# A change to a kernel

A Trainium2 kernel in raw Bass for eight cores. Each change is traced through the code before it is run; then its result is given, and at the end why.

## The inputs

From the reference program:

~~~python
D_MODEL = 2048
BATCH = 2
SEQ = 4096
DEPTH = 1
GLA_HEADS = 4
GLA_DK = D_MODEL // (2 * GLA_HEADS)
GLA_DV = D_MODEL // GLA_HEADS
GLA_RANK = 16
GLA_TAU = 16.0
GLA_CHUNK = 64
FOX_HEADS = 8
FOX_DH = 128
FOX_BLOCK = 128
D_FF = 5632
CONV_W = 3
PLE_DIM = 256
LN_EPS = 1e-5
RMS_EPS = 1e-6
ALPHA = (2 * DEPTH) ** 0.25
BETA = (8 * DEPTH) ** -0.25
GLA_QK = GLA_HEADS * GLA_DK
GLA_V = GLA_HEADS * GLA_DV
FOX_W = FOX_HEADS * FOX_DH
SPLITS = (GLA_QK, GLA_QK, GLA_V, GLA_V, GLA_RANK,
          FOX_W, FOX_W, FOX_W, FOX_HEADS,
          D_MODEL, D_MODEL)
N_IN = sum(SPLITS)
def setup_inputs(seed: int = 0) -> dict:
    key = jax.random.key(seed)
    ks = jax.random.split(key, 24)
    f32 = jnp.float32
    def nrm(k, shape, scale):
        return jax.random.normal(k, shape, f32) * scale
    L = DEPTH
    return {
        "x": nrm(ks[0], (BATCH, SEQ, D_MODEL), 1.0),
        "p": nrm(ks[1], (DEPTH, BATCH, SEQ, PLE_DIM), 1.0),
        "w_in": nrm(ks[2], (L, D_MODEL, N_IN), D_MODEL ** -0.5),
        "w_gla_lr": nrm(ks[3], (L, GLA_RANK, GLA_QK), GLA_RANK ** -0.5),
        "b_gla_lr": nrm(ks[4], (L, GLA_QK), 0.1),
        "gla_norm_g": 1.0 + nrm(ks[5], (L, GLA_DV), 0.02),
        "b_forget": jax.random.uniform(ks[6], (L, FOX_HEADS), f32, 1.0, 5.0),
        "w_branch_gla": nrm(ks[7], (L, GLA_V, D_MODEL), GLA_V ** -0.5),
        "w_branch_fox": nrm(ks[8], (L, FOX_W, D_MODEL), FOX_W ** -0.5),
        "w_out": nrm(ks[9], (L, D_MODEL, D_MODEL), BETA * D_MODEL ** -0.5),
        "ln1_g": 1.0 + nrm(ks[10], (L, D_MODEL), 0.02),
        "ln1_b": nrm(ks[11], (L, D_MODEL), 0.02),
        "w_gate": nrm(ks[12], (L, D_MODEL, D_FF), D_MODEL ** -0.5),
        "w_up": nrm(ks[13], (L, D_MODEL, D_FF), D_MODEL ** -0.5),
        "conv_w": nrm(ks[14], (L, CONV_W, D_FF), CONV_W ** -0.5),
        "conv_b": nrm(ks[15], (L, D_FF), 0.02),
        "w_down": nrm(ks[16], (L, D_FF, D_MODEL), BETA * D_FF ** -0.5),
        "ln2_g": 1.0 + nrm(ks[17], (L, D_MODEL), 0.02),
        "ln2_b": nrm(ks[18], (L, D_MODEL), 0.02),
        "w_ple_gate": nrm(ks[19], (L, D_MODEL, D_MODEL), D_MODEL ** -0.5),
        "w_ple_proj": nrm(ks[20], (L, PLE_DIM, D_MODEL), BETA * PLE_DIM ** -0.5),
    }
~~~

## The kernel

This version passes the check below. Parts that the changes do not touch are left out, as marked.

~~~python
import numpy as np
import concourse.bass as bass
import concourse.mybir as mybir
from concourse.bass_utils import run_bass_kernel_spmd
F32 = mybir.dt.float32
BF16 = mybir.dt.bfloat16
AF = mybir.ActivationFunctionType
ALU = mybir.AluOpType
D = 2048
S_LEN = 4096
NWIN = 4098
NOWN = 1026
# ... lines 13 to 19 left out
DC = 16
# ... lines 21 to 25 left out
C_GQ, C_GK, C_GV, C_GR, C_GLR = 0, 1024, 2048, 4096, 6144
C_FQ, C_FK, C_FV, C_FF, C_MA, C_MB = 6160, 7184, 8208, 9232, 9240, 11288
FOX_TILES = [(512 * k, 512) for k in range(6)] + [(OWN0 + 342 * k, 342) for k in range(3)]
NRT = OWN0 // 512
# ... lines 30 to 45 left out
    def up(self, name, *key, by=1):
        s = self.get(name)
        self.now[name] += by
        self.value[name, key] = self.now[name]
        return s, by
    def on(self, name, *key):
        return self.get(name), self.counted.get((name, key), 1)
# ... lines 53 to 58 left out
class Ring:
    def __init__(self, banks):
        self.banks, self.n, self.freed = banks, 0, {}
    def take(self):
        bank = self.banks[self.n % len(self.banks)]
        self.n += 1
        return bank, self.freed.pop(bank, None)
    def freed_by(self, bank, *signal):
        self.freed[bank] = signal
def emit(nc, F):
    def din(name, shape, dt=F32):
        return nc.dram_tensor(name, list(shape), dt, kind="ExternalInput").ap()
# ... lines 71 to 76 left out
    x512 = din("x512", [6, 128, DC * 512])
    x342 = din("x342", [3, 128, DC * 342])
    xr = din("xr", [NRT, 128, DC * 512])
    xtok = din("xtok", [NXC, 128, NPRE * 256])
    reset_own_d = din("reset_own", [128, NOWN])
    w_fox = din("w_fox", [4, 3, 128, DC * 256])
# ... lines 83 to 89 stand in the diff
    blr_d = din("blr", [128, 8])
    gn_d = din("gn", [128, 4])
    bf_d = din("bfor", [128, 8])
    w_bg = din("w_branch_gla", [DC, 128, D])
    w_bf = din("w_branch_fox", [DC, 128, 1024])
    w_out = din("w_out", [DC, 128, D])
# ... lines 96 to 109 left out
    def panel(tile, kc):
        return tile.rearrange("p (k n) -> p k n", k=kc)
    NA_BYTES = 212736
    arena = nc.alloc_sbuf_tensor("arena", [128, NA_BYTES // 4], F32)
    top = [0]
    def sb(shape, dt, at=None):
        n = 1
        for s_ in shape[1:]:
            n *= s_
        nbytes = n * (2 if dt == BF16 else 4)
        off = (top[0] if at is None else at) + 31
        off = off // 32 * 32
        assert off + nbytes <= NA_BYTES, (off, nbytes)
        top[0] = off + nbytes
        v = arena[0:shape[0], off // 4:(off + nbytes) // 4]
        if dt == BF16:
            v = v.bitcast(BF16)
        if len(shape) == 3:
            v = v.rearrange("p (a b) -> p a b", a=shape[1])
        elif len(shape) == 4:
            v = v.rearrange("p (a b c) -> p a b c", a=shape[1], b=shape[2])
        return v
    psum = nc.alloc_psum_tensor("psum", [128, 8 * 512], F32)[:, :]
    ps = [psum[:, 512 * i:512 * i + 512] for i in range(8)]
    pairs = [psum[:, 1024 * i:1024 * i + 1024].rearrange("p (a n) -> p a n", a=2) for i in range(2)]
    bank_of = {}
    ident = sb([128, 128], BF16)
# ... lines 137 to 145 left out
    nblr = sb([128, 8], F32)
# ... lines 147 to 151 left out
    wlr = sb([32, 1024], BF16)
    WG16 = sb([128, DC, 16], BF16)
    ones33 = sb([128, NBLK], F32)
    assert top[0] <= 12288
    C0, C1, CEPS_LN, CEPS_RMS = (cst[:, i:i + 1] for i in range(4))
    OFF_XT = 12288
    OFF_OFT = OFF_XT + 32832
    OFF_OGT = OFF_OFT + 16416
    OFF_LOCAL = OFF_OGT + 32832
    XT = sb([128, DC, NOWN], BF16, at=OFF_XT)
    OFT = sb([128, 8, NOWN], BF16, at=OFF_OFT)
    OGT = sb([128, 16, NOWN], BF16, at=OFF_OGT)
    XTF = [XT.rearrange("p a b -> p (a b)")[:, i * DC * 512:(i + 1) * DC * 512].rearrange("p (a b) -> p a b", a=DC)
           for i in range(2)]
    KT = [sb([128, 2, NWIN], BF16, at=OFF_OGT + 16392 * k) for k in range(2)]
    VA = [sb([128, NBLK, 2, 130], BF16, at=OFF_LOCAL if k == 0 else None) for k in range(2)]
    QT = [sb([128, 2, NOWN], BF16) for _ in range(2)]
# ... lines 169 to 178 left out
    TMP = [sb([128, 1026], F32) for _ in range(2)]
    OP = sb([128, 3, 130], F32)
    RD = sb([128, 4], F32)
    ON = [sb([128, 3, 128], BF16) for _ in range(2)]
    t8 = sb([128, 32], F32)
    OFF_WF = top[0]
# ... lines 185 to 201 stand in the diff
    KHt = sb([128, NQ, 256], BF16)
    Vh = sb([128, NQ, 512], BF16)
    Lb = [sb([128, NOWN], F32) for _ in range(2)]
    Bb = [sb([128, NOWN], F32) for _ in range(2)]
# ... lines 206 to 268 left out
    n_it = len(items)
# ... lines 270 to 282 left out
    def fox_groups(g):
        for ti, (t0, n) in enumerate(FOX_TILES):
            nb = len(tile_blks(t0, n))
            yield from (("k", ti, h) for h in range(2))
            yield from (("v", ti, tb) for tb in range(nb))
            if g == 0:
                yield "ff", ti, 0
            if t0 >= OWN0:
                yield from (("q", ti, h) for h in range(2))
# ... lines 292 to 297 stand in the diff
        alone = 6 if g == 1 else 0
        cols = [0] * alone + [256 if what == "v" else FOX_TILES[ti][1] for what, ti, k in todo[alone:]]
        done = 0
        def step(kk):
            yield ("att", kk)
            if kk == 2 and g >= 2:
                yield ("turn", g - 2)
        for j, p in enumerate(todo):
            if g == 0 and p == ("ff", 0, 0):
                yield ("consts",)
            for dc in range(DC):
                upto = (sum(cols[:j]) * DC + cols[j] * dc) * n_steps // (sum(cols) * DC) if sum(cols) else 0
                for kk in range(done, upto):
                    yield from step(kk)
                done = max(done, upto)
# ... lines 313 to 327 stand in the diff
    panel_end = {}
    for h in range(4):
# ... lines 330 to 333 left out
    for grp in range(2):
# ... lines 335 to 367 left out
    def barrier(e, me, k):
        e.drain().then_inc(*F.up("end_" + me, k))
        for other in ("pe", "act", "dve", "pool", "sp"):
            if other != me:
                e.wait_ge(*F.on("end_" + other, k))
    def pe_program(pe):
        ring = Ring([6, 7])
# ... lines 375 to 390 left out
        ring = Ring([0, 1, 2])
        turned = Ring([6, 7])
# ... lines 393 to 458 left out
        for h in range(4):
# ... lines 460 to 486 left out
            for half in range(2):
                w = WPG[bufno["r%d" % half, h]]
                pe.wait_ge(*F.on("wg_in%d" % bufno["r%d" % half, h], "r%d" % half, h))
                for v2 in range(2):
                    for ai, (a, n) in enumerate(tiles3):
# ... lines 492 to 494 left out
                        step = vc * 3 + ai
# ... lines 496 to 500 left out
        ring = Ring([0, 1, 2, 3, 4, 5])
        ring.n = (max(bank_of["gr", 3, 3, 2], 0) + 1) % 6
        ring.freed = pending | {3: ("gla_dve", "os", 3, NQ - 1), 4: ("gla_dve", "state", 3, NQ - 2, 0), 5: ("gla_dve", "state", 3, NQ - 2, 1)}
# ... lines 504 to 521 left out
        ring = Ring(list(range(8)))
# ... lines 523 to 539 left out
        def up(grp, fl, ai):
            w, (a, n) = wp4(("up", grp, fl), DC), ttiles(NREAL)[ai]
            if ai == 0:
                panel_ready(("up", grp, fl))
            project(("up", grp, fl, ai), ("out_up", grp, fl, ai), 128, n, lambda dc: w[:, dc, :],
                    lambda dc: X1b[:, dc, HALO + a:HALO + a + n], DC)
        for grp in range(2):
            first = 0
            if grp == 0:
# ... lines 549 to 558 left out
                first = 2
# ... lines 560 to 589 left out
        for k, (dch, ai) in enumerate(ple_order):
            if k >= 4:
                ple_proj(dch, ai)
            ple_gate(dch, ai)
            if k == 0:
                pe_sums(pe, ring, 2, 1, SACC2[:, 512:1024], QACC2[:, 512:1024], "ln_dve")
        barrier(pe, "pe", 6)
# ... lines 597 to 602 stand in the diff
                elif what == "cum":
                    pe.wait_ge(*F.on("lf", 8))
                    for k, m in enumerate((tri, ones)):
                        pe.matmul(ps[k][:, 0:NBLK * 8], lhsT=m, rhs=LF.rearrange("p b h -> p (b h)"), start=True, stop=True).then_inc(
# ... lines 607 to 612 stand in the diff
                    pe_fox_attend(pe, slots, g - 1, args[0])
    def pe_fox_project(pe, project, ring, g, what, ti, k, part):
        t0, n = FOX_TILES[ti]
        (xb, X), (wk, wv, wq) = fox_x(g, ti), WF[g % 2]
# ... lines 617 to 650 left out
    def pe_fox_attend(pe, slots, g, kk):
        K, V, Q = KT[g % 2], VA[g % 2], QT[g % 2]
# ... lines 653 to 680 left out
        if kk >= 2:
# ... lines 682 to 684 left out
            first, last = it == first_it[kind, h, t], it == last_it[kind, h, t]
# ... lines 686 to 706 left out
            m.then_inc(*F.up("pv", g, it))
# ... lines 708 to 710 left out
    def pe_fox_turn(pe, slots, g, h, t):
        slot, busy = slots.take()
# ... lines 713 to 716 left out
        for i in range(3):
            m = pe.transpose(pairs[slot][:, 0, i * 57:i * 57 + 57].bitcast(BF16), ON[(h * 3 + t) % 2][0:QB, i, :], ident[0:QB, 0:QB])
        m.then_inc(*F.up("grp", "ot", g, h, t))
# ... lines 720 to 771 stand in the diff
            pe.wait_ge(*F.on("xk_in%d" % (xc % 3), xc))
            for k in range(4):
                bank, busy = ring.take()
# ... lines 775 to 777 left out
                for b in range(NPRE):
                    m = pe.matmul(ps[bank], lhsT=XK[xc % 3][:, b, k // 2 * 128:k // 2 * 128 + 128], rhs=KH[:, b, k % 2 * 512:k % 2 * 512 + 512],
                                  start=(b == 0), stop=(b == NPRE - 1))
                m.then_inc(*F.up("pre_pe", "pm", xc, k))
# ... lines 782 to 787 stand in the diff
            bank_of["ln", which, what, ai] = bank
            if busy:
                pe.wait_ge(*F.on(*busy))
            pe.wait_ge(*F.on(by, what + "acc", which, ai, down_last[-1] if which == 2 and ai else DC - 1))
# ... lines 792 to 794 left out
    def act_program(act):
        for g in range(5):
            for what, *args in fox_order(g):
                if what == "proj":
                    if args[3] == DC - 1:
                        act_fox_project(act, g, *args[:3])
                elif what == "consts":
# ... lines 802 to 807 stand in the diff
            act.wait_ge(*F.on("grp", "glr", ai))
            if ai == 0:
                act.wait_ge(*F.on("glr0"))
            act.copy(out=GLR[0:16, a:a + n], in_=ps[bank_of["glr", ai]][0:16, 0:n]).then_inc(*F.up("gla_act", "glr", ai))
# ... lines 812 to 814 left out
        for h in range(4):
# ... lines 816 to 819 left out
            for tb in range(NQ):
                if tb in (1, 4) and h < 3:
                    act_decays(act, h + 1, tb // 4)
                if tb % 2:
                    act.wait_ge(*F.on("grp", "gv", h, 1, tb))
                    act.copy(out=Vh[0:QB, tb, 256:512], in_=ps[bank_of["gv", h, 1, tb]][0:QB, 0:256]).then_inc(*F.up("gla_act", "v", h, 1, tb))
# ... lines 826 to 828 left out
                act.copy(out=KHt[0:QB, tb, :], in_=ps[bank_of["kt", h, tb]][0:QB, 0:128].bitcast(BF16)).then_inc(*F.up("gla_act", "kt", h, tb))
            act_state(act, h, 0)
            for vc in range(4):
                for ai, (a, n) in enumerate(tiles3):
                    step = vc * 3 + ai
# ... lines 834 to 836 left out
                    act.activation(out=SG[:, vc, a:a + n], in_=ps[bank_of["gr", h, vc, ai]][:, 0:n], func=AF.Silu, scale=1.0,
                                   bias=C0).then_inc(*F.up("gla_act", "sg", h, vc, ai))
# ... lines 839 to 873 left out
        for grp in range(2):
# ... lines 875 to 901 left out
        for k, (dch, ai) in enumerate(ple_order):
            act.wait_ge(*F.on("ln_act", "x2", ai, dch))
            act.activation(out=R2[:, dch, ai * 512:ai * 512 + 512], in_=R2[:, dch, ai * 512:ai * 512 + 512], func=AF.Identity,
                           scale=ln2g[:, dch:dch + 1], bias=ln2b[:, dch:dch + 1]).then_inc(*F.up("ln_act", "x2f", k))
# ... lines 906 to 963 left out
    def act_softplus(act, h):
        for kc in range(2):
            for ai, (a, n) in enumerate(tiles3):
# ... lines 967 to 969 left out
                act.activation(out=Lb[kc][:, a:a + n], in_=ps[bank_of["z", h, kc, ai]][:, 0:n], func=AF.Exp, scale=-1.0,
                               bias=nblr[:, h * 2 + kc:h * 2 + kc + 1]).then_inc(*F.up("gla_act", "z", h, kc, ai))
            act.wait_ge(*F.on("gla_act", "z", h, kc, 2))
            act.activation(out=Lb[kc], in_=Lb[kc], func=AF.Ln, scale=1.0, bias=C1).then_inc(*F.up("gla_act", "lsp", h, kc))
    def act_decays(act, h, kc):
        act.wait_ge(*F.on("gla_dve", "bcum", h, kc))
        act.activation(out=EBL[:, h % 2, kc, 0:NQ], in_=Bb[kc].rearrange("p (b t) -> p b t", t=QB)[:, :, QB - 1], func=AF.Exp,
                       scale=-1.0 / 16, bias=C0).then_inc(*F.up("gla_act", "ebl", h, kc))
# ... lines 978 to 980 left out
    def act_state(act, h, tb):
# ... lines 982 to 990 left out
        act.copy(out=Sbf[tb % 2], in_=Sst).then_inc(*F.up("gla_act", "sbf", h, tb))
    def act_squares(act, h, tb):
# ... lines 993 to 995 left out
        act.activation(out=JUNK[0:QB], in_=OS[0:QB, tb, :], func=AF.Square, scale=1.0, bias=C0[0:QB], accum_out=SS[0:QB, tb:tb + 1]).then_inc(
            *F.up("gla_act", "ss", h, tb))
    def act_norm_out(act, h):
        act.wait_ge(*F.on("gla_act", "ss", h, NQ - 1))
        act.activation(out=RS[0:QB, 0:NQ], in_=SS[0:QB, 0:NQ], func=AF.Ln, scale=1.0 / 512, bias=CEPS_RMS[0:QB]).then_inc(*F.up("gla_act", "lnss", h))
        act.wait_ge(*F.on("gla_act", "lnss", h))
        act.activation(out=RS[0:QB, 0:NQ], in_=RS[0:QB, 0:NQ], func=AF.Exp, scale=-0.5, bias=C0[0:QB]).then_inc(*F.up("gla_act", "rs", h))
        act.wait_ge(*F.on("gla_act", "rs", h))
        for tb in range(NQ):
            if tb >= 2:
                act.wait_ge(*F.on("gla_pe", "t", h, tb - 2))
# ... lines 1007 to 1036 stand in the diff
        act.wait_ge(*F.on("ln_act", "lnvar", which, ai))
        act.activation(out=RS, in_=RS, func=AF.Exp, scale=-0.5, bias=C0).then_inc(*F.up("ln_act", "rstd", which, ai))
    def act_affine1(act, ai, dch):
        a, n = ttiles(NOWN)[ai]
        act.wait_ge(*F.on("ln_dve", "xn", 1, ai, dch))
        act.activation(out=X1b[:, dch, a:a + n], in_=R1[:, dch, a:a + n], func=AF.Identity, scale=ln1g[:, dch:dch + 1],
                       bias=ln1b[:, dch:dch + 1]).then_inc(*F.up("ln_act", "x1", ai, dch))
    def act_affine2(act, ai, dch):
        act.wait_ge(*F.on("ln_dve", "xn", 2, ai, dch))
        act.activation(out=X2b[:, dch, HALO + ai * 512:HALO + ai * 512 + 512], in_=R2[:, dch, ai * 512:ai * 512 + 512], func=AF.Identity,
                       scale=ln2g[:, dch:dch + 1], bias=ln2b[:, dch:dch + 1]).then_inc(*F.up("ln_act", "x2", ai, dch))
    def dve_program(dve):
        dve.memset(wlr[:], 0.0).then_inc(*F.up("wlr0"))
        dve.memset(ones[:], 1.0)
        dve.memset(ones33[:], 1.0)
        for i, v in enumerate((0.0, 1.0, 1e-5, 1e-6)):
# ... lines 1053 to 1058 stand in the diff
                dve.memset(VA[g % 2][:, :, :, 128:130], 1.0).then_inc(*F.up("va1", g))
            for what, *args in fox_order(g):
                if what == "proj":
                    if args[3] == DC - 1:
                        dve_fox_project(dve, g, *args[:3])
                elif what == "cum":
                    dve_fox_sums(dve)
                elif what == "consts":
                    dve.wait_ge(*F.on("consts_sp"))
                    dve.tensor_scalar(out=nblr[:], in0=nblr[:], scalar1=-1.0, scalar2=None, op0=ALU.mult)
# ... lines 1069 to 1079 stand in the diff
            for kc in range(2):
                for ai, (a, n) in enumerate(tiles3):
                    step = kc * 6 + ai * 2
                    dve.wait_ge(*F.on("grp", "gk", h, kc, ai))
                    dve.wait_ge(*F.on("gla_act", "en", h, kc))
                    if step == 0 and h:
                        dve.wait_ge(*F.on("gla_pe", "a", h - 1, NQ - 1))
                    dve.tensor_tensor(out=KNT[:, kc, a:a + n], in0=ps[bank_of["gk", h, kc, ai]][:, 0:n], in1=Lb[kc][:, a:a + n], op=ALU.mult).then_inc(
# ... lines 1088 to 1094 left out
                    dve.scalar_tensor_tensor(out=QPT[:, kc, a:a + n], in0=ps[bank_of["gq", h, kc, ai]][:, 0:n], scalar=256.0 ** -0.5,
                                             in1=Bb[kc][:, a:a + n], op0=ALU.mult, op1=ALU.mult).then_inc(*F.up("gla_dve", "qhat", h, kc, ai))
# ... lines 1097 to 1179 left out
        for grp in range(2):
# ... lines 1181 to 1212 left out
                    dve.tensor_tensor(out=HB[:, fl, a:a + n], in0=ps[bank_of["up", grp, fl, ai]][:, 0:n], in1=GE[:, a:a + n], op=ALU.mult).then_inc(
                        *F.up("out_up", grp, fl, ai))
# ... lines 1215 to 1247 left out
        for k, (dch, ai) in enumerate(ple_order):
# ... lines 1249 to 1254 left out
            dve.tensor_tensor(out=YO[k % 4], in0=ps[bank_of["pp", dch, ai]], in1=SGT[k % 2], op=ALU.mult).then_inc(*F.up("out_pp", k))
            dve.wait_ge(*F.on("out_pp", k))
            dve.wait_ge(*F.on("ln_act", "x2f", k))
            dve.tensor_tensor(out=YO[k % 4], in0=YO[k % 4], in1=R2[:, dch, ai * 512:ai * 512 + 512], op=ALU.add).then_inc(*F.up("yo", k))
            if k == 0:
                dve_stats(dve, 2, 1, 512, MU2, RS2)
        barrier(dve, "dve", 6)
    def dve_sums(dve, h, kc):
# ... lines 1263 to 1265 left out
        dve.tensor_tensor_scan(out=Bb[kc], data0=reset_own, data1=Lb[kc], initial=0.0, op0=ALU.mult, op1=ALU.add).then_inc(
# ... lines 1267 to 1273 left out
    def dve_gated(dve, h, tb):
        dve.wait_ge(*F.on("gla_pe", "t", h, tb))
        dve.wait_ge(*F.on("gla_act", "sg", h, 3, 2))
        for vc in range(4):
            dve.scalar_tensor_tensor(out=OGT[:, h * 4 + vc, tb * QB:(tb + 1) * QB], in0=ps[bank_of["t", h, tb]][:, vc * 57:vc * 57 + 57].bitcast(BF16),
# ... lines 1279 to 1320 stand in the diff
            b0, nb = tile_blks(t0, n)[0], len(tile_blks(t0, n))
            rows = blk(b0)[1]
# ... lines 1323 to 1325 left out
            dve.tensor_tensor(out=t8[0:rows, 0:nb * 8].rearrange("p (b h) -> p b h", b=nb),
                              in0=ps[bank_of["ff", g, ti, k]][0:rows, 0:nb * 8].rearrange("p (b h) -> p b h", b=nb),
                              in1=bfor[0:rows].unsqueeze(1).broadcast_to([rows, nb, 8]), op=ALU.add).then_inc(*F.up("out_ff", ti))
# ... lines 1329 to 1367 left out
        if kk in (0, 20):
# ... lines 1369 to 1451 left out
    def pool_program(pool):
        def fox_tile(g, ti, q):
            xb, X = fox_x(g, ti)
            src = panel(x512[ti] if ti < 6 else x342[ti - 6], DC)
            pool.dma_start(out=X[:, 4 * q:4 * q + 4, :], in_=src[:, 4 * q:4 * q + 4, :]).then_inc(*F.up("x_in%d%d" % (xb, q), g, ti, by=16))
        def fox_weights(g, k):
            pool.dma_start(out=WF[g % 2][k], in_=panel(w_fox[g, k], DC)).then_inc(*F.up("w%s_in%d" % ("kvq"[k], g % 2), g, by=16))
        for q in range(4):
            fox_tile(0, 0, q)
            pool.dma_start(out=WF[0][0][:, 4 * q:4 * q + 4, :], in_=panel(w_fox[0, 0], DC)[:, 4 * q:4 * q + 4, :]).then_inc(
                *F.up("wk0_in%d" % q, by=16))
        fox_weights(0, 1)
        pool.dma_start(out=WFF, in_=panel(w_ff, DC)).then_inc(*F.up("wff_in", by=16))
        pool.dma_start(out=ident[:], in_=ident_d).then_inc(*F.up("consts_pool", 0, by=16))
        pool.dma_start(out=trib[:], in_=tri_d).then_inc(*F.up("consts_pool", 1, by=16))
        pool.wait_ge(*F.on("wlr0"))
        pool.dma_start(out=wlr[0:16, :], in_=w_lr).then_inc(*F.up("consts_pool", 2, by=16))
        for g in range(4):
            for ti in range(len(FOX_TILES)):
                if (g, ti) == (0, 2):
                    pool.wait_ge(*F.on("consts_pool", 2))
                    barrier(pool, "pool", 0)
                if g or ti:
                    if g * 9 + ti >= 2:
                        pool.wait_ge(*F.on("grp", *x_last[(g, ti - 2) if ti >= 2 else (g - 1, ti + 7)]))
# ... lines 1477 to 1479 left out
                    fox_weights(0, 2)
                if g == 0 and ti >= 7:
# ... lines 1482 to 1505 stand in the diff
            elif xc >= 3:
                pool.wait_ge(*F.on("pre_pe", "pm", xc - 3, 3))
            pool.dma_start(out=XK[xc % 3], in_=xtok[xc].rearrange("p (b n) -> p b n", b=NPRE)).then_inc(*F.up("xk_in%d" % (xc % 3), xc, by=16))
            if xc == 5:
                for g in range(4):
                    pool.dma_start(out=XT[:, 4 * g:4 * g + 4, :], in_=xT_v[:, 4 * g:4 * g + 4, OWN0:NWIN]).then_inc(*F.up("xt_in%d" % g, by=16))
        for i, p in enumerate(gla_panels):
            what, h = p
            if i >= 4:
                pool.wait_ge(*F.on("grp", *panel_end[gla_panels[i - 4]]))
# ... lines 1516 to 1522 stand in the diff
            for k, (src, kc) in enumerate(((w_ma, DC), (w_mb, DC), (w_bg, DC), (w_bf, 8))):
                if dch >= 2:
                    pool.wait_ge(*F.on("grp", "m%d" % k, dch - 2, 2))
                elif k == 0:
                    pool.wait_ge(*F.on("grp", *(("gr", 3, 3, 2) if dch else ("s0", 3, 1, 1))))
                pool.dma_start(out=WM[dch % 2][k], in_=panel(src[dch], kc)).then_inc(*F.up("wm_in%d%d" % (dch % 2, k), dch, by=16))
            if dch == 1:
                pool.wait_ge(*F.on("gla_dve", "og", 3, NQ - 1, 3))
            if 2 <= dch < N_BESIDE + 2:
                pool.dma_start(out=WO[dch - 2], in_=w_out[dch - 2]).then_inc(*F.up("wo_in%d" % (dch - 2), dch - 2, by=16))
        barrier(pool, "pool", 3)
        for dch in range(N_BESIDE, DC):
            pool.dma_start(out=WO[dch], in_=w_out[dch]).then_inc(*F.up("wo_in%d" % dch, dch, by=16))
        def mlp_panel(i):
# ... lines 1537 to 1543 left out
            pool.dma_start(out=wp4(p, kc), in_=panel(src, kc)).then_inc(*F.up("wf_in%d" % (i % 4), *p, by=16))
# ... lines 1545 to 1578 left out
    def sp_program(sp):
        small = ((tri, tri_d), (kmask, kmask_d), (halo, halo_d), (nblr, blr_d), (gn, gn_d), (bfor, bf_d),
# ... lines 1581 to 1599 left out
    for program, engine in for_engines:
# ... lines 1601 to 1608 left out
def kernel(x, p, w_in, w_gla_lr, b_gla_lr, gla_norm_g, b_forget, w_branch_gla, w_branch_fox, w_out,
# ... lines 1610 to 1615 left out
    def tiles(w, n):
        w = np.asarray(w, f)
        r, c = w.shape
        return np.ascontiguousarray(w.reshape(r // 128, 128, c // n, n).transpose(2, 1, 0, 3).reshape(c // n, 128, r // 128 * n))
    wi = np.asarray(w_in, f)[0]
    wd = np.asarray(w_down, f)[0]
    shared = {
        "ident": np.eye(128, dtype=f),
        "tri": np.ascontiguousarray(np.triu(np.ones((128, 128), f))),
        "reset_own": np.ascontiguousarray(np.tile((np.arange(NOWN) % QB != 0).astype(f)[None, :], (128, 1))),
# ... lines 1626 to 1632 stand in the diff
        "w_gla_lr": np.ascontiguousarray(np.asarray(w_gla_lr, f)[0]),
        "blr": pc(np.asarray(b_gla_lr)[0], 8),
        "gn": pc(np.asarray(gla_norm_g)[0], 4),
        "bfor": np.ascontiguousarray(np.tile(np.asarray(b_forget, f)[0][None, :], (128, 1))),
        "w_branch_gla": tiles(np.asarray(w_branch_gla, f)[0], 128),
        "w_branch_fox": tiles(np.asarray(w_branch_fox, f)[0], 128),
# ... lines 1639 to 1667 left out
        m["xr"] = np.stack([tiles(back[512 * t:512 * t + 512].T, 512)[0] for t in range(NRT)])
# ... lines 1669 to 1681 left out
~~~

## The check

Each version is built for the chip and then run in the instruction-level simulator with its race detector on. The run must end, and the outputs must be finite and agree with the reference within bounds. A version can fail by a data race, a semaphore race, a deadlock, NaN or inf, wrong values, a read of memory that it has not written, or a refusal by the build. The simulator fills memory that was never written with NaN and refuses most reads of bytes that still belong to an earlier tile.

## Change 1, to the kernel above

~~~diff
--- before.py
+++ after.py
@@ -83,7 +83,7 @@
     w_ff = din("w_ff", [128, DC * 8])
     w_glr = din("w_glr", [128, DC * 16])
     w_gla = {"k": din("w_gk", [4, 128, DC * 256]), "q": din("w_gq", [4, 128, DC * 256]),
-             "K": din("w_gkk", [128, DC * 1024]), "v": din("w_gv", [8, 128, DC * 256]), "r": din("w_gr", [8, 128, DC * 256])}
+             "K": din("w_gkk", [8, 128, DC * 128]), "v": din("w_gv", [8, 128, DC * 256]), "r": din("w_gr", [8, 128, DC * 256])}
     w_ma = din("w_ma", [DC, 128, D])
     w_mb = din("w_mb", [DC, 128, D])
     w_lr = din("w_gla_lr", [16, 1024])
@@ -185,17 +185,18 @@
     WF = [[sb([128, DC, 256], BF16) for _ in range(3)] for _ in range(2)]
     assert top[0] <= NA_BYTES
     MT = [sb([128, DC, 256], BF16, at=OFF_OGT + h * 8208) for h in range(4)]
-    CP = [sb([128, 513], F32, at=OFF_OGT + c * 2080) for c in range(8)]
+    CPA = sb([128, 8 * 513], F32, at=OFF_OGT)
+    CP = [CPA[:, c * 513:(c + 1) * 513] for c in range(8)]
     KH = sb([128, NPRE, 1024], BF16, at=OFF_LOCAL)
     XK = [sb([128, NPRE, 256], BF16)]
-    GLRP = [sb([32, 512], BF16) for _ in range(2)]
+    OFF_WGK = OFF_WF
+    WGK = [sb([128, DC, 128], BF16, at=OFF_WGK + 4096 * c) for c in range(8)]
+    GLRP = [sb([32, 512], BF16, at=NA_BYTES - 8192 if k == 0 else None) for k in range(2)]
     LP = [sb([128, 512], F32) for _ in range(2)]
     KHF = [sb([128, 512], BF16) for _ in range(2)]
-    OFF_WGK = top[0]
-    assert OFF_WGK >= OFF_WF
-    WGK = sb([128, DC, 1024], BF16)
+    assert top[0] <= NA_BYTES
     XK += [sb([128, NPRE, 256], BF16, at=OFF_WGK + 12288 * k) for k in range(2)]
-    OFF_PANELS = OFF_WGK + 8192
+    OFF_PANELS = OFF_WGK + 9920
     KNT = sb([128, 2, NOWN], BF16, at=OFF_LOCAL)
     QPT = sb([128, 2, NOWN], BF16)
     KHT = sb([128, 2, NOWN], BF16)
@@ -292,6 +293,8 @@
     def fox_x(g, ti):
         k, n = (g * 9 + ti) % 2, FOX_TILES[ti][1]
         return k, XTF[k].rearrange("p a b -> p (a b)")[:, 0:DC * n].rearrange("p (a b) -> p a b", a=DC)
+    steps = [(t, c) for t in range(NRT) for c in range(8)]
+    PT = 16
     def fox_order(g):
         todo = list(fox_groups(g)) if g < 4 else []
         n_steps = n_it + 2 if g else 0
@@ -313,15 +316,35 @@
                 yield ("proj", *p, dc)
             if g == 1 and j == 0:
                 yield ("cum",)
+        if g == 4:
+            yield ("pglr", 0)
+            yield ("pz", 0)
+            for i in range(PT):
+                for dc in range(DC):
+                    upto = (i * DC + dc) * n_steps // (PT * DC)
+                    for kk in range(done, upto):
+                        yield from step(kk)
+                    done = upto
+                    if dc == 3 and i:
+                        yield ("pt", i - 1)
+                    if dc == 4:
+                        yield ("pdec", i)
+                    if dc == 8 and i + 1 < PT:
+                        yield ("pz", i + 1)
+                    if dc == 12 and i % 8 == 6 and i + 2 < PT:
+                        yield ("pglr", i // 8 + 1)
+                    yield ("pk", i, dc)
+                yield ("khf", i)
         for kk in range(done, n_steps):
             yield from step(kk)
+        if g == 4:
+            yield ("pt", PT - 1)
     def fox_by(g, what, ti, k):
         return "act" if k % 2 == 0 else "dve"
     x_last = {}
     for g in range(4):
         for p in fox_groups(g):
             x_last[g, p[1]] = (p[0], g, p[1], p[2])
-    steps = [(t, c) for t in range(NRT) for c in range(8)]
     tiles3 = ttiles(NOWN)
     gla_panels = [(what, h) for h in range(4) for what in ("k", "q", "v0", "v1", "r0", "r1")]
     bufno = {p: i % 4 for i, p in enumerate(gla_panels)}
@@ -597,6 +620,9 @@
     def pe_fox(pe, project, ring):
         slots = Ring([0, 1])
         for g in range(5):
+            if g == 4:
+                first, second = Ring([6]), Ring([7])
+                first.freed, second.freed = {6: ring.freed[6]}, {7: ring.freed[7]}
             for what, *args in fox_order(g):
                 if what == "proj":
                     pe_fox_project(pe, project, ring, g, *args)
@@ -607,6 +633,18 @@
                             *F.up("grp", "cum", k))
                 elif what == "consts":
                     barrier(pe, "pe", 0)
+                elif what == "pglr":
+                    pe_pre_glr(pe, second, args[0])
+                elif what == "pz":
+                    pe_pre_z(pe, second, args[0])
+                elif what == "pk":
+                    pe_pre_k(pe, first, *args)
+                elif what == "pt":
+                    pe_pre_turn(pe, second, args[0])
+                elif what == "khf":
+                    pass
+                elif what == "pdec":
+                    pass
                 elif what == "turn":
                     pe_fox_turn(pe, slots, args[0], 1, 2)
                 else:
@@ -720,52 +758,19 @@
         slots.freed_by(slot, "att_dve", "oft", g, h * 3 + t)
     def pe_prefix(pe):
         small, big, turned = Ring([0, 1]), Ring([2, 3, 4, 5]), Ring([6, 7])
-        pe.wait_ge(*F.on("wg16_in"))
         lag = 3
-        for i in range(len(steps) + lag):
+        for i in range(PT, len(steps) + lag):
             if i < len(steps):
                 t, c = steps[i]
-                X = XTF[t % 2]
-                for t2 in [0] if i == 0 else [t + 1] if c == 6 and t + 1 < NRT else []:
-                    bank, busy = small.take()
-                    bank_of["pglr", t2] = bank
-                    if busy:
-                        pe.wait_ge(*F.on(*busy))
-                    for dc in range(DC):
-                        if dc % 4 == 0:
-                            pe.wait_ge(*F.on("xr_in%d%d" % (t2 % 2, dc // 4), t2))
-                        m = pe.matmul(ps[bank][0:16, :], lhsT=WG16[:, dc, :], rhs=XTF[t2 % 2][:, dc, :], start=(dc == 0), stop=(dc == DC - 1))
-                    m.then_inc(*F.up("pre_pe", "pglr", t2))
-                    small.freed_by(bank, "pre_act", "pglr", t2)
-                bank, busy = small.take()
-                bank_of["pz", i] = bank
-                if busy:
-                    pe.wait_ge(*F.on(*busy))
-                if c == 0:
-                    pe.wait_ge(*F.on("pre_act", "pglr", t))
-                pe.matmul(ps[bank], lhsT=wlr[:, c * 128:c * 128 + 128], rhs=GLRP[t % 2], start=True, stop=True).then_inc(*F.up("pre_pe", "pz", i))
-                small.freed_by(bank, "pre_act", "pz", i)
-                bank, busy = big.take()
-                bank_of["pk", i] = bank
-                if busy:
-                    pe.wait_ge(*F.on(*busy))
-                if i == 0:
-                    pe.wait_ge(*F.on("wgk_in"))
+                if c == 6 and t + 1 < NRT:
+                    pe_pre_glr(pe, small, t + 1)
+                elif i == PT:
+                    pe_pre_glr(pe, small, t)
+                pe_pre_z(pe, small, i)
                 for dc in range(DC):
-                    m = pe.matmul(ps[bank], lhsT=WGK[:, dc, c * 128:c * 128 + 128], rhs=X[:, dc, :], start=(dc == 0), stop=(dc == DC - 1))
-                m.then_inc(*F.up("pre_pe", "pk", i))
-                big.freed_by(bank, "pre_dve", "khf", i)
-            if i >= lag:
-                k = i - lag
-                bank, busy = turned.take()
-                bank_of["pt", k] = bank
-                if busy:
-                    pe.wait_ge(*F.on(*busy))
-                pe.wait_ge(*F.on("pre_dve", "khf", k))
-                for b in range(4):
-                    m = pe.transpose(ps[bank][:, b * 64:b * 64 + 64].bitcast(BF16), KHF[k % 2][:, b * 128:b * 128 + 128], ident)
-                m.then_inc(*F.up("pre_pe", "pt", k))
-                turned.freed_by(bank, "pre_dve", "kh", k)
+                    pe_pre_k(pe, big, i, dc)
+            if i >= PT + lag:
+                pe_pre_turn(pe, turned, i - lag)
         ring = Ring(list(range(8)))
         pe.wait_ge(*F.on("pre_dve", "kh", len(steps) - 1))
         for xc in range(NXC):
@@ -782,6 +787,55 @@
                 ring.freed_by(bank, *(("pre_act", "mt_act") if k % 2 else ("pre_dve", "mt_dve")), xc, k)
         pe.wait_ge(*F.on("pre_act", "mt_act", NXC - 1, 3))
         pe.wait_ge(*F.on("pre_dve", "mt_dve", NXC - 1, 2))
+    def pe_pre_glr(pe, ring, t):
+        bank, busy = ring.take()
+        bank_of["pglr", t] = bank
+        if busy:
+            pe.wait_ge(*F.on(*busy))
+        if t == 0:
+            pe.wait_ge(*F.on("wg16_in"))
+        for dc in range(DC):
+            if dc % 4 == 0:
+                pe.wait_ge(*F.on("xr_in%d%d" % (t % 2, dc // 4), t))
+            m = pe.matmul(ps[bank][0:16, :], lhsT=WG16[:, dc, :], rhs=XTF[t % 2][:, dc, :], start=(dc == 0), stop=(dc == DC - 1))
+        m.then_inc(*F.up("pre_pe", "pglr", t))
+        ring.freed_by(bank, "pre_act", "pglr", t)
+    def pe_pre_z(pe, ring, i):
+        t, c = steps[i]
+        bank, busy = ring.take()
+        bank_of["pz", i] = bank
+        if busy:
+            pe.wait_ge(*F.on(*busy))
+        if c == 0:
+            pe.wait_ge(*F.on("pre_act", "pglr", t))
+        pe.matmul(ps[bank], lhsT=wlr[:, c * 128:c * 128 + 128], rhs=GLRP[t % 2], start=True, stop=True).then_inc(*F.up("pre_pe", "pz", i))
+        ring.freed_by(bank, "pre_act", "pz", i)
+    def pe_pre_k(pe, ring, i, dc):
+        t, c = steps[i]
+        if dc == 0:
+            bank, busy = ring.take()
+            bank_of["pk", i] = bank
+            if busy:
+                pe.wait_ge(*F.on(*busy))
+            if i == 0:
+                pe.wait_ge(*F.on("wgk_first"))
+            if i == 6:
+                pe.wait_ge(*F.on("wgk_last"))
+        bank = bank_of["pk", i]
+        m = pe.matmul(ps[bank], lhsT=WGK[c][:, dc, :], rhs=XTF[t % 2][:, dc, :], start=(dc == 0), stop=(dc == DC - 1))
+        if dc == DC - 1:
+            m.then_inc(*F.up("pre_pe", "pk", i))
+            ring.freed_by(bank, "pre_dve", "khf", i)
+    def pe_pre_turn(pe, ring, k):
+        bank, busy = ring.take()
+        bank_of["pt", k] = bank
+        if busy:
+            pe.wait_ge(*F.on(*busy))
+        pe.wait_ge(*F.on("pre_dve", "khf", k))
+        for b in range(4):
+            m = pe.transpose(ps[bank][:, b * 64:b * 64 + 64].bitcast(BF16), KHF[k % 2][:, b * 128:b * 128 + 128], ident)
+        m.then_inc(*F.up("pre_pe", "pt", k))
+        ring.freed_by(bank, "pre_dve", "kh", k)
     def pe_sums(pe, ring, which, ai, sums, squares, q_by):
         for what, src, by in (("s", sums, "ln_dve"), ("q", squares, q_by)):
             bank, busy = ring.take()
@@ -802,6 +856,12 @@
                     barrier(act, "act", 0)
                 elif what == "att":
                     act_fox_attend(act, g - 1, args[0])
+                elif what == "pglr":
+                    act_pre_glr(act, args[0])
+                elif what == "pz":
+                    act_pre_z(act, args[0])
+                elif what == "pdec":
+                    act_pre_decay(act, args[0])
         barrier(act, "act", 1)
         act_prefix(act)
         for ai, (a, n) in enumerate(tiles3):
@@ -1007,30 +1067,38 @@
             act.activation(out=ON16[tb % 2][0:QB], in_=OS[0:QB, tb, :], func=AF.Identity, scale=RS[0:QB, tb:tb + 1],
                            bias=C0[0:QB]).then_inc(*F.up("gla_act", "on", h, tb))
     def act_prefix(act):
-        for i in range(len(steps) + 1):
+        for i in range(PT, len(steps) + 1):
             if i < len(steps):
                 t, c = steps[i]
-                for t2 in [0] if i == 0 else [t + 1] if c == 7 and t + 1 < NRT else []:
-                    act.wait_ge(*F.on("pre_pe", "pglr", t2))
-                    if t2 < 2:
-                        act.wait_ge(*F.on("pre_dve", "glrp0", t2))
-                    act.copy(out=GLRP[t2 % 2][0:16, :], in_=ps[bank_of["pglr", t2]][0:16, :]).then_inc(*F.up("pre_act", "pglr", t2))
-                act.wait_ge(*F.on("pre_pe", "pz", i))
-                if i >= 2:
-                    act.wait_ge(*F.on("pre_dve", "khf", i - 2))
-                act.activation(out=LP[i % 2], in_=ps[bank_of["pz", i]], func=AF.Exp, scale=-1.0, bias=nblr[:, c:c + 1]).then_inc(*F.up("pre_act", "pz", i))
-                act.wait_ge(*F.on("pre_act", "pz", i))
-                act.activation(out=LP[i % 2], in_=LP[i % 2], func=AF.Ln, scale=1.0, bias=C1).then_inc(*F.up("pre_act", "plsp", i))
-            if i >= 1:
-                k = i - 1
-                act.wait_ge(*F.on("pre_dve", "pcum", k))
-                act.activation(out=LP[k % 2], in_=CP[steps[k][1]][:, 0:512], func=AF.Exp, scale=-1.0 / 16, bias=C0).then_inc(*F.up("pre_act", "pdec", k))
+                if i == PT:
+                    act_pre_glr(act, t)
+                if c == 7 and t + 1 < NRT:
+                    act_pre_glr(act, t + 1)
+                act_pre_z(act, i)
+            if i >= PT + 1:
+                act_pre_decay(act, i - 1)
         for xc in range(NXC):
             for k in (1, 3):
                 act.wait_ge(*F.on("pre_pe", "pm", xc, k))
                 for h in (2, 3):
                     act.copy(out=MT[h][:, xc * 2 + k // 2, :], in_=ps[bank_of["m", xc, k]][:, (h - 2) * 256:(h - 1) * 256]).then_inc(
                         *F.up("pre_act", "mt_act", xc, k))
+    def act_pre_glr(act, t):
+        act.wait_ge(*F.on("pre_pe", "pglr", t))
+        if t < 2:
+            act.wait_ge(*F.on("pre_dve", "glrp0", t))
+        act.copy(out=GLRP[t % 2][0:16, :], in_=ps[bank_of["pglr", t]][0:16, :]).then_inc(*F.up("pre_act", "pglr", t))
+    def act_pre_z(act, i):
+        t, c = steps[i]
+        act.wait_ge(*F.on("pre_pe", "pz", i))
+        if i >= 2:
+            act.wait_ge(*F.on("pre_dve", "khf", i - 2))
+        act.activation(out=LP[i % 2], in_=ps[bank_of["pz", i]], func=AF.Exp, scale=-1.0, bias=nblr[:, c:c + 1]).then_inc(*F.up("pre_act", "pz", i))
+        act.wait_ge(*F.on("pre_act", "pz", i))
+        act.activation(out=LP[i % 2], in_=LP[i % 2], func=AF.Ln, scale=1.0, bias=C1).then_inc(*F.up("pre_act", "plsp", i))
+    def act_pre_decay(act, k):
+        act.wait_ge(*F.on("pre_dve", "pcum", k))
+        act.activation(out=LP[k % 2], in_=CP[steps[k][1]][:, 0:512], func=AF.Exp, scale=-1.0 / 16, bias=C0).then_inc(*F.up("pre_act", "pdec", k))
     def act_rstd(act, which, ai, RS):
         act.wait_ge(*F.on("ln_dve", "var", which, ai))
         act.activation(out=RS, in_=RS, func=AF.Ln, scale=1.0, bias=CEPS_LN).then_inc(*F.up("ln_act", "lnvar", which, ai))
@@ -1053,6 +1121,8 @@
             dve.memset(cst[:, i:i + 1], v)
         dve.memset(LF, 0.0).then_inc(*F.up("lf0"))
         for g in range(5):
+            if g == 4:
+                dve_pre_begin(dve)
             if g < 4:
                 if g >= 2:
                     dve.wait_ge(*F.on("pv", g - 2, n_it - 1))
@@ -1069,11 +1139,17 @@
                     barrier(dve, "dve", 0)
                 elif what == "turn":
                     dve_fox_turned(dve, args[0], 1, 2)
-                else:
+                elif what == "pz":
+                    dve_pre_sums(dve, args[0])
+                elif what == "khf":
+                    dve_pre_decayed(dve, args[0])
+                elif what == "pt":
+                    dve_pre_turned(dve, args[0])
+                elif what == "att":
                     dve_fox_attend(dve, g - 1, args[0])
         barrier(dve, "dve", 1)
+        dve_prefix(dve)
         dve.memset(GLR, 0.0).then_inc(*F.up("glr0"))
-        dve_prefix(dve)
         for kc in range(2):
             dve_sums(dve, 0, kc)
         for h in range(4):
@@ -1279,42 +1355,49 @@
                                      scalar=gn[:, vc:vc + 1], in1=SG[:, vc, tb * QB:(tb + 1) * QB], op0=ALU.mult, op1=ALU.mult).then_inc(
                                          *F.up("gla_dve", "og", h, tb, vc))
     def dve_prefix(dve):
-        for k in range(2):
-            dve.memset(GLRP[k], 0.0).then_inc(*F.up("pre_dve", "glrp0", k))
-        for c in range(8):
-            dve.memset(CP[c][:, 512:513], 0.0).then_inc(*F.up("pre_dve", "cp0", c))
-        for i in range(len(steps) + 4):
+        for i in range(PT, len(steps) + 4):
             if i < len(steps):
-                t, c = steps[i]
-                if t:
-                    dve.wait_ge(*F.on("pre_dve", "pcum", i - 8))
-                    dve.wait_ge(*F.on("pre_act", "pdec", i - 8))
-                else:
-                    dve.wait_ge(*F.on("pre_dve", "cp0", c))
-                dve.tensor_copy(out=CP[c][:, 0:1], in_=CP[c][:, 512:513]).then_inc(*F.up("pre_dve", "pfront", i))
-                dve.wait_ge(*F.on("pre_act", "plsp", i))
-                dve.wait_ge(*F.on("pre_dve", "pfront", i))
-                dve.tensor_tensor_scan(out=CP[c][:, 1:513], data0=C1.broadcast_to([128, 512]), data1=LP[i % 2], initial=CP[c][:, 0:1],
-                                       op0=ALU.mult, op1=ALU.add).then_inc(*F.up("pre_dve", "pcum", i))
-            if 1 <= i <= len(steps):
-                k = i - 1
-                dve.wait_ge(*F.on("pre_act", "pdec", k))
-                dve.wait_ge(*F.on("pre_pe", "pk", k))
-                if k >= 2:
-                    dve.wait_ge(*F.on("pre_pe", "pt", k - 2))
-                dve.tensor_tensor(out=KHF[k % 2], in0=ps[bank_of["pk", k]], in1=LP[k % 2], op=ALU.mult).then_inc(*F.up("pre_dve", "khf", k))
-            if i >= 4:
-                k = i - 4
-                t, c = steps[k]
-                dve.wait_ge(*F.on("pre_pe", "pt", k))
-                dve.tensor_copy(out=KH[:, t * 4:t * 4 + 4, c * 128:c * 128 + 128],
-                                in_=ps[bank_of["pt", k]][:, 0:256].bitcast(BF16).rearrange("p (b f) -> p b f", b=4)).then_inc(*F.up("pre_dve", "kh", k))
+                dve_pre_sums(dve, i)
+            if PT + 1 <= i <= len(steps):
+                dve_pre_decayed(dve, i - 1)
+            if i >= PT + 4:
+                dve_pre_turned(dve, i - 4)
         for xc in range(NXC):
             for k in (0, 2):
                 dve.wait_ge(*F.on("pre_pe", "pm", xc, k))
                 for h in (0, 1):
                     dve.tensor_copy(out=MT[h][:, xc * 2 + k // 2, :], in_=ps[bank_of["m", xc, k]][:, h * 256:(h + 1) * 256]).then_inc(
                         *F.up("pre_dve", "mt_dve", xc, k))
+    def dve_pre_begin(dve):
+        dve.wait_ge(*F.on("grp", "q", 3, 8, 1))
+        for k in range(2):
+            dve.memset(GLRP[k], 0.0).then_inc(*F.up("pre_dve", "glrp0", k))
+        dve.wait_ge(*F.on("pv", 2, n_it - 1))
+        for c in range(8):
+            dve.memset(CP[c][:, 512:513], 0.0).then_inc(*F.up("pre_dve", "cp0", c))
+    def dve_pre_sums(dve, i):
+        t, c = steps[i]
+        if t:
+            dve.wait_ge(*F.on("pre_dve", "pcum", i - 8))
+            dve.wait_ge(*F.on("pre_act", "pdec", i - 8))
+        else:
+            dve.wait_ge(*F.on("pre_dve", "cp0", c))
+        dve.tensor_copy(out=CP[c][:, 0:1], in_=CP[c][:, 512:513]).then_inc(*F.up("pre_dve", "pfront", i))
+        dve.wait_ge(*F.on("pre_act", "plsp", i))
+        dve.wait_ge(*F.on("pre_dve", "pfront", i))
+        dve.tensor_tensor_scan(out=CP[c][:, 1:513], data0=C1.broadcast_to([128, 512]), data1=LP[i % 2], initial=CP[c][:, 0:1],
+                               op0=ALU.mult, op1=ALU.add).then_inc(*F.up("pre_dve", "pcum", i))
+    def dve_pre_decayed(dve, k):
+        dve.wait_ge(*F.on("pre_act", "pdec", k))
+        dve.wait_ge(*F.on("pre_pe", "pk", k))
+        if k >= 2:
+            dve.wait_ge(*F.on("pre_pe", "pt", k - 2))
+        dve.tensor_tensor(out=KHF[k % 2], in0=ps[bank_of["pk", k]], in1=LP[k % 2], op=ALU.mult).then_inc(*F.up("pre_dve", "khf", k))
+    def dve_pre_turned(dve, k):
+        t, c = steps[k]
+        dve.wait_ge(*F.on("pre_pe", "pt", k))
+        dve.tensor_copy(out=KH[:, t * 4:t * 4 + 4, c * 128:c * 128 + 128],
+                        in_=ps[bank_of["pt", k]][:, 0:256].bitcast(BF16).rearrange("p (b f) -> p b f", b=4)).then_inc(*F.up("pre_dve", "kh", k))
     def dve_fox_project(dve, g, what, ti, k):
         t0, n = FOX_TILES[ti]
         if what == "ff":
@@ -1482,24 +1565,31 @@
                     fox_weights(1, ti - 7)
                 if g == 1 and ti == 2:
                     fox_weights(1, 2)
+                if g == 3 and ti == 4:
+                    pool.wait_ge(*F.on("grp", "q", 2, 8, 1))
+                    pool.dma_start(out=WG16, in_=panel(w_glr, DC)).then_inc(*F.up("wg16_in", by=16))
+                    for c in range(6):
+                        pool.dma_start(out=WGK[c], in_=panel(w_gla["K"][c], DC)).then_inc(*F.up("wgk_first", by=16))
                 if g in (1, 2) and ti == 4:
                     pool.wait_ge(*F.on("grp", "q", g - 1, 8, 1))
                     for k in range(3):
                         fox_weights(g + 1, k)
-        pool.dma_start(out=WG16, in_=panel(w_glr, DC)).then_inc(*F.up("wg16_in", by=16))
-        for t in range(2):
-            pool.wait_ge(*F.on("grp", *x_last[3, 7 + t]))
-            for g in range(4):
-                pool.dma_start(out=XTF[t][:, 4 * g:4 * g + 4, :], in_=panel(xr[t], DC)[:, 4 * g:4 * g + 4, :]).then_inc(
-                    *F.up("xr_in%d%d" % (t % 2, g), t, by=16))
-            if t == 1:
-                pool.dma_start(out=WGK, in_=panel(w_gla["K"], DC)).then_inc(*F.up("wgk_in", by=16))
-        barrier(pool, "pool", 1)
-        for t in range(2, NRT):
-            pool.wait_ge(*F.on("pre_pe", "pk", t * 8 - 9))
+        def rest_tile(t):
             for g in range(4):
                 pool.dma_start(out=XTF[t % 2][:, 4 * g:4 * g + 4, :], in_=panel(xr[t], DC)[:, 4 * g:4 * g + 4, :]).then_inc(
                     *F.up("xr_in%d%d" % (t % 2, g), t, by=16))
+        pool.wait_ge(*F.on("grp", *x_last[3, 7]))
+        rest_tile(0)
+        pool.wait_ge(*F.on("grp", "k", 3, 8, 1))
+        for c in (6, 7):
+            pool.dma_start(out=WGK[c], in_=panel(w_gla["K"][c], DC)).then_inc(*F.up("wgk_last", by=16))
+        pool.wait_ge(*F.on("grp", *x_last[3, 8]))
+        rest_tile(1)
+        for t in range(2, NRT):
+            if t == 2 + PT // 8:
+                barrier(pool, "pool", 1)
+            pool.wait_ge(*F.on("pre_pe", "pk", t * 8 - 9))
+            rest_tile(t)
         for xc in range(NXC):
             if 1 <= xc < 3:
                 pool.wait_ge(*F.on("pre_pe", "pk", len(steps) - 1))
@@ -1516,7 +1606,7 @@
             elif i >= 2:
                 pool.wait_ge(*F.on("pre_pe", "pm", NXC - 1, 3))
             else:
-                pool.wait_ge(*F.on("pre_pe", "pk", len(steps) - 1))
+                pool.wait_ge(*F.on("pre_dve", "kh", len(steps) - 1))
             tile = w_gla[what[0]][h * 2 + int(what[1]) if what[1:] else h]
             pool.dma_start(out=WPG[i % 4], in_=panel(tile, DC)).then_inc(*F.up("wg_in%d" % (i % 4), *p, by=16))
         for dch in range(DC):
@@ -1626,7 +1716,7 @@
         "w_fox": np.ascontiguousarray(np.stack([tiles(wi[:, c:c + 1024], 256) for c in (C_FK, C_FV, C_FQ)], 1)),
         "w_ff": tiles(wi[:, C_FF:C_FF + 8], 8)[0],
         "w_glr": tiles(wi[:, C_GLR:C_GLR + 16], 16)[0],
-        "w_gkk": tiles(wi[:, C_GK:C_GK + 1024], 1024)[0],
+        "w_gkk": tiles(wi[:, C_GK:C_GK + 1024], 128),
         "w_gk": tiles(wi[:, C_GK:C_GK + 1024], 256), "w_gq": tiles(wi[:, C_GQ:C_GQ + 1024], 256),
         "w_gv": tiles(wi[:, C_GV:C_GV + D], 256), "w_gr": tiles(wi[:, C_GR:C_GR + D], 256),
         "w_ma": tiles(wi[:, C_MA:C_MA + D], 128), "w_mb": tiles(wi[:, C_MB:C_MB + D], 128),
~~~

### Trace

1. Hunks in order.
 - `w_gkk` becomes eight 128-column panels.
 - The arena: `CPA` packed at `OFF_OGT`, `WGK` as eight tiles from `OFF_WF`, `GLRP`/`LP`/`KHF` in the top 8192 bytes, `OFF_PANELS = OFF_WGK + 9920`.
 - `fox_order`: for g = 4, 16 prefix steps (`PT`) are interleaved with the attention of head pair 3.
 - PE: rings on bank 6 and bank 7, helpers, prefix from step 16.
 - ACT, DVE: helpers and dispatch; `GLR` memset moves after `dve_prefix`.
 - Pool: `WG16`/`WGK` loads move into g = 3; barrier 1 moves between `xr` tiles 3 and 4; panels 0 and 1 wait on `kh`.
 - Host: `w_gkk` layout.

2. Layout of the weights. `tiles(..., 128)` gives [8, 128, 2048]; `panel(w_gla["K"][c], DC)` is [128, 16, 128], the shape of `WGK[c]`. The use is `WGK[c][:, dc, :]`. The fp32-to-bf16 cast is on a GpSimd DMA, which is where the Trainium skill's DMA page puts casts. Shapes agree.

3. Top of the arena, in bytes. 212736 - 8192 = 204544, a multiple of 32. `GLRP` 2 x 1024 ends at 206592, `LP` 2 x 2048 at 210688, `KHF` 2 x 1024 at 212736. The new assert holds with equality. The old assert on WF gives `OFF_WF` <= 163584, so `WF[1][1]` ends by 204544. Only `WF[1][2]`, the q weights of g = 3, can lie below. `dve_pre_begin` first waits for `"q", 3, 8, 1`, the last read of them. ACT and DVE writes to `LP` and `KHF` follow PE work issued after that projection. No live bytes are hit.

4. Does `CPA` touch the K still used by pair 3? `OFF_OGT` = 12288 + 32832 + 16416 = 61536. `CPA` takes 8 * 513 * 4 = 16416 and ends at 77952. `KT[1]` is asked for at 77928 and rounds up to 77952. They meet without overlap. `KT[0]` underneath was read by the attention of g = 2, and the memset waits for `"pv", 2, n_it - 1`.

5. Does `KH` overwrite live V? `OFF_LOCAL` = 94368. `VA[0]` has 33 * 2 * 130 * 2 = 17160 bytes and ends at 111528; `VA[1]`, which pair 3 reads, begins at 111552. Each t fills four rows of 2048 bytes, so steps 0..15 (t = 0, 1) write 94368..110752, inside dead `VA[0]`. Step 16 would reach further, and it runs only after barrier 1. `PT = 16` is therefore exact.

6. `WGK` on `WF`. Tiles 0..5 take 24576 bytes, all of `WF[0]`, whose last reader is g = 2; Pool waits for `"q", 2, 8, 1`. Tiles 6 and 7 take `WF[1][0]`, the k weights of g = 3; Pool waits for `"k", 3, 8, 1`. Six DMAs share `wgk_first` with one key. `up` overwrites `value[name, key]`, so the stored count ends at 96, the full total, and an early partial completion cannot meet it. That assumes `counted` holds those final values; its filling is left out. `wgk_last` ends at 32. PE waits at steps 0 and 6, each before first use.

7. X tiles. `(27 + 7) % 2` = 0, so `xr` tile 0 goes over the tile of `x_last[3, 7]` and tile 1 over that of `x_last[3, 8]`. Tile 2 waits for `pk` 7 and tile 3 for `pk` 15, both made inside g = 4, before PE's barrier 1. Pool meets barrier 1 at t = 4, then waits for `pk` 23. Could Pool and PE block each other there? PE needs Pool's barrier, and Pool needs only `pk` 15 for it. It closes.

8. PSUM. Projection banks 6 and 7 are idle at g = 4; `first` and `second` inherit `ring.freed[6]` and `[7]`, set by the last projections. Bank 6 holds only `pk`. Bank 7 sees `pglr`, `pz`, `pt` in turn, each take waiting for the previous evacuation. Transposes in bank 7 clear written-bits of that bank alone, so the open `pk` group in bank 6 keeps its own. The prefix's fresh rings carry no busy signals, but DVE's `kh` 15 and ACT's `pz` 15 precede their barrier 1.

9. Order run by hand. Start: `pglr 0`, `pz 0`; i = 0: `pdec 0` at dc 4, `pz 1` at dc 8, `khf 0` at the end. PE `pz 0` waits for ACT's copy, `pz 1` for ACT's exp 0. i = 1: `pk` 1 waits for `khf 0`, which needs `pdec 0` and `pk` 0, both earlier in the list. `pt 0` at dc 3 waits for exp 1 and `khf 0`; `pz 2` at dc 8 waits for `kh 0`, given at `pt 0`. ACT's `LP` reuse waits for `khf i - 2`.
 Middle: i = 6 puts `pz 7` at dc 8 and `pglr 1` at dc 12; `pz 8` at i = 7 waits for that copy and for `kh 6`. For i = 14, 16 < 16 is false, so there is no `pglr 2` here.
 Last: `khf 15`, the remaining attention, then `pt 15`. PE, ACT and DVE walk one list and each wait among them points to an earlier entry or to the same one. The inner waits of the attention step are left out.

10. Dispatch. PE passes `khf` and `pdec`; DVE's old `else` is now `elif what == "att"`, so `pk`, `pglr` and `pdec` are ignored there. ACT ignores `pk`, `pt`, `khf`. No new name falls into an attention call.

11. Prefix from 16. PE does `pe_pre_glr(2)` at i = 16 and tile t + 1 at c = 6; ACT matches at i = 16 and c = 7. `pt` covers 16..47 (lag 3, last i = 50), DVE's turned 16..47 (last i = 51). Nothing is skipped or doubled. `GLRP[0]` is rewritten for t = 2 after `pz` 7 is long read.

12. Constants used earlier: `wlr` and `ident` are loaded before barrier 0; `nblr` is negated before DVE's barrier 0. `WG16` is waited for at t = 0. The rows 16..31 of `GLRP` are zeroed, with `glrp0` waited for by ACT.

13. Panels. The old `OFF_WGK`: `KH` ends at 143520, `XK[0]` 155808, `GLRP` 157856, `LP` 161952, `KHF` 164000; old panels began at 172192. The constant 9920 keeps that if `OFF_WF` is 162272, which also fits the asserts, though lines 169 to 178 are left out. A panel reaching over 204544 could meet `GLRP`; waiting for the last `kh` puts every read of `GLRP`, `LP` and `KHF` behind it. `XK[1]` and `XK[2]` still follow the last `pk`.

14. The moved `GLR` memset: ACT still waits for `glr0`, after its own prefix, and DVE needs nothing from that copy to finish its prefix. Could something else placed near the top, loaded by SP after barrier 1, now hit `LP`? SP's lines and the tile addresses are left out, so this stays open.

15. Weighing. No fault follows from the printed lines. The riskiest new access is the `KH` write beside live attention, closed by 110752 < 111552 and `dve.wait_ge(*F.on("pv", 2, n_it - 1))`. The residue is the hidden layout near 204544; were it wrong, a data race would be met first. The forecast is a pass.

Verdict before the run: it passes the check (chance of passing: 77 in 100).

### Result

The version passed the check.

## Why change 1 passed

A near version failed with a data race:

~~~text
PsumBankConflict: PSUM bank conflict (core 0): PE WRITE(psum) and the earlier Activation READ(psum) both use PSUM bank 7, partitions 0-31, and nothing orders them: the earlier instruction is Activation instruction #392 and engine PE is only synchronized with Activation instructions through #391.
Prior Instruction I-25513 : ACT TensorCopy out=[dt.bfloat16@arena_set+67116:[[106368, 128], [1, 342]]] in=[dt.float32@psum_set+3584:[[4096, 128], [1, 342]]]  update:S[out_q_act]++1
[cut]
~~~

From that version to this one:

~~~diff
--- before.py
+++ after.py
@@ -620,6 +620,8 @@
     def pe_fox(pe, project, ring):
         slots = Ring([0, 1])
-        first, second = Ring([6]), Ring([7])
         for g in range(5):
+            if g == 4:
+                first, second = Ring([6]), Ring([7])
+                first.freed, second.freed = {6: ring.freed[6]}, {7: ring.freed[7]}
             for what, *args in fox_order(g):
                 if what == "proj":
~~~

The easiest place to break is the hand-over of PSUM banks 6 and 7 from the fox projections to the prefix at g = 4, where barrier 1 no longer stands between them. `Ring.take` returns `self.freed.pop(bank, None)`, so a fresh ring gives no signal and `if busy:` skips the wait.

The near version built `first, second = Ring([6]), Ring([7])` empty. Its message names an ACT copy from `psum_set+3584` = 7 * 512, bank 7, 342 columns, raising `out_q_act`: the evacuation of a q projection. PE was synchronized through #391, one short of #392. The PE writer is cut off; likely it is `pglr` 0, the first take of bank 7, whose 16 output rows lie in partitions 0-31.

Here `first.freed, second.freed = {6: ring.freed[6]}, {7: ring.freed[7]}` carries the last evacuation signals over, so the first `pe_pre_glr` and `pe_pre_k` wait. In the kernel before the change, the fresh rings of `pe_prefix` were protected by barrier 1, printed for ACT as `barrier(act, "act", 1)`; the call of PE is in lines left out.

The rule is in the message and on the PSUM page: two engines may not use one bank and quadrant unordered. That page says the chip does not arbitrate two such accesses made at the same time but raises an error; not run on a chip.

The trace in hindsight. The forecast was right. Step 8 decided it: "`first` and `second` inherit `ring.freed[6]` and `[7]`" is exactly what the near version lacked, though that step also rested on left-out lines, in which the projections fill `ring.freed`. Step 15 ranked the `KH` write beside `VA[1]` as the riskiest access; the near run points to bank 7 instead. Step 6 assumed how `counted` is filled, step 9 left out the inner attention waits, step 13 inferred `OFF_WF` as 162272, and step 14 stayed open. The pass settles for the simulator that none of these hides a fault the check sees.

To carry over. When work is moved ahead of a barrier and takes its PSUM banks through a new allocator object, check that the new object inherits each bank's last release signal, or that another wait orders the first write behind that release, because an empty one adds no wait of its own to the first write.
